# A change to a kernel

A Trainium2 kernel in raw Bass. Each change is traced through the code before it is run; then its result is given, and at the end why.

## The inputs

From the reference program:

~~~python
D_MODEL = 1024
BATCH = 1
SEQ = 256
DEPTH = 1
D_MIX = D_MODEL
ATTN_WIDTH = D_MIX // 2
N_DIFF_HEADS = 4
DIFF_HEAD_DIM = ATTN_WIDTH // (2 * N_DIFF_HEADS)
DIFF_V_DIM = 2 * DIFF_HEAD_DIM
ATTN_QK = N_DIFF_HEADS * 2 * DIFF_HEAD_DIM
POOL_WIDTH = D_MIX - ATTN_WIDTH
POOL_WINDOWS = (2, 4, 8, 16)
N_POOL_GROUPS = len(POOL_WINDOWS)
POOL_GROUP_DIM = POOL_WIDTH // N_POOL_GROUPS
D_IN_PROJ = 2 * ATTN_QK + ATTN_WIDTH + POOL_WIDTH
ROPE_THETA = 500000.0
ROPE_DIM = DIFF_HEAD_DIM // 4
Q_BLOCK = 128
N_EXPERTS = 32
TOP_K = 4
D_EXPERT = D_MODEL
SWIGLU_LIMIT = 7.0
SWIGLU_ALPHA = 1.702
MOE_BLOCK = 128
PLE_DIM = 256
EPS = 1e-6
N_Q_HEADS = 8
N_KV_HEADS = 2
GROUP = N_Q_HEADS // N_KV_HEADS
HEAD_DIM = 64
ROT_DIM = HEAD_DIM // 4
WINDOW = 128
ATTN_BLOCK = 128
ATTN_WIDTH_2 = N_Q_HEADS * HEAD_DIM
KV_WIDTH = N_KV_HEADS * HEAD_DIM
HGRN_HEADS = 4
HGRN_KEY_DIM = 128
HGRN_VAL_DIM = 128
HGRN_KEY_WIDTH = HGRN_HEADS * HGRN_KEY_DIM
HGRN_WIDTH = HGRN_HEADS * HGRN_VAL_DIM
def setup_inputs(seed=0):
    out = dict(first_inputs(seed))
    for name, value in second_inputs(seed + 1).items():
        if name != "x":
            out[name + "_2"] = value
    return out
def setup_inputs(seed=0):
    import zlib
    import numpy as np
    out = dict(_drawn_inputs(seed))
    spreads = {}
    factors = {'lam_k2': 5.372,
     'b_gate': 3.732,
     'b_up': 8.0,
     'b_down': 6.212,
     'ple_gate_norm': 6.747,
     'ple_post_norm': 5.24,
     'norm1_w_2': 4.134,
     'q_norm_w_2': 8.0,
     'k_norm_w_2': 7.299,
     'attn_sinks_2': 200.0,
     'hgrn_lower_bounds_2': 2.836,
     'hgrn_norm_w_2': 20.326,
     'b_router_group_2': 64.0,
     'b_router_expert_2': 64.0,
     'norm2_w_2': 8.0,
     'w_router_group_2': 3.638,
     'w_router_expert_2': 3.527,
     'w_gate_experts_2': 3.305,
     'w_up_experts_2': 3.115,
     'w_down_experts_2': 3.111}
    for name, (base, spread) in spreads.items():
        noise = np.random.default_rng([zlib.crc32(name.encode()), seed]).standard_normal(out[name].shape)
        drawn = base * np.exp(spread * noise) if base else spread * noise
        out[name] = __import__('jax').numpy.asarray(drawn.astype(out[name].dtype))
    for name, factor in factors.items():
        out[name] = (out[name] * factor).astype(out[name].dtype)
    return out
~~~

## The kernel

This version passes the check below. Parts that the changes do not touch are left out, as marked.

~~~python
import math
from contextlib import ExitStack
import numpy as np
import concourse.bass as bass
from concourse import mybir
from concourse.bass import ds
F32 = mybir.dt.float32
I32 = mybir.dt.int32
BF16 = mybir.dt.bfloat16
ALU = mybir.AluOpType
ACT = mybir.ActivationFunctionType
X = mybir.AxisListType.X
P = 128
T = 256
TT = T // P
# ... lines 16 to 19 left out
E = 32
CAP, CAP2 = 64, 32
# ... lines 22 to 24 left out
SLOTS = 6
SLOT = 4096
# ... lines 27 to 35 left out
def two_blocks(nc, w, out):
    ctx = ExitStack()
    sems = {}
    def sem(name):
        if name not in sems:
            sems[name] = ctx.enter_context(nc.semaphore(name))
        return sems[name]
    def sb(name, shape, dt=F32):
        return ctx.enter_context(nc.sbuf_tensor(name, shape, dt))
    with ctx:
# ... lines 46 to 50 left out
        Z = sb("Z", [P, TT, 4864])
        scr = sb("scr", [P, 9216])
        ps = ctx.enter_context(nc.psum_tensor("ps", [P, 8, 512], F32))
        ident = sb("ident", [P, P])
# ... lines 55 to 85 left out
        def bank(k):
            return ps[:, k, :]
# ... lines 88 to 108 left out
        act_g2, act_t2, act_h2 = (Z[:, 0, 4096 + P * k:4096 + P * (k + 1)] for k in range(3))
# ... lines 110 to 124 left out
        back = moe[:, 1640:1896]
        picked = moe[:, 1896:2408]
        hid = moe[:, 2408:2920]
# ... lines 128 to 137 left out
        X_DVE = {name: n + 1 for n, name in enumerate(("one_hot", "picked", "min", "clip", "prod", "hidden", "gated"))}
        X_ACT = {name: n + 1 for n, name in enumerate(("rows", "sigmoid", "hid", "y"))}
# ... lines 140 to 146 left out
        homes = [ring[:, s, :] for s in range(SLOTS)] + [scr[:, 0:SLOT], scr[:, SLOT:2 * SLOT], Z[:, 0, 0:SLOT], both_x[:, :]]
        def slot(s, c, n):
            return homes[s][:, 0:c * n].rearrange("p (c n) -> p c n", c=c)
# ... lines 150 to 168 left out
        PER = (6, 3)
        HOME = ((0, 1, 2, 3, 6, 7, 4, 5), (4, 5, 0, 1, 6, 7, 8, 2, 3))
        QUAD, TRIPLE = 4, 3
# ... lines 172 to 174 left out
        def place(k, u, i):
            return HOME[k][(PER[k] * u + i) % len(HOME[k])]
        def earlier_uses(k, u, i):
            return (PER[k] * u + i) // len(HOME[k])
# ... lines 179 to 197 left out
        LAST = ({"gate": 1, "up": 3, "down": 5}, {"gate_up": 1, "down": 2})
        NEXT = (["one_hot", "one_hot", "bias", "picked"], ["one_hot", "one_hot", "picked"])
        OWN = (["gated", "gated", "gate_min", "clip", "prod", "hidden", "hid"], ["gated", "gated", "prod", "hidden"])
        AHEAD = ("one_hot", "picked", "rows", "gathered", "turned")
        STEPS = {"act": ["rows", "sigmoid", "back", "hid", "y"], "pe": ["gathered", "turned", "back", "hid", "scattered"]}
# ... lines 203 to 209 left out
        def done_by(q, who, step):
            return sem(f"m_{who}_{step}" if q[0] == "m" else q + who)
        def after(eng, k, q, who, step, p):
            eng.wait_ge(done_by(q, who, step), count(k, q, who, step, p))
        def stage(eng, k, q, n, name):
            used = sem(f"used{k + 1}" if q[0] == "m" else f"over_used{k}")
            eng.wait_ge(used, n * PER[k] + (LAST[k][name] + 1))
# ... lines 217 to 245 left out
        rows_out = out[0].rearrange("(a p) n -> p a n", p=P)
        block = ctx.enter_context(nc.Block())
        @block.sync
        def _(sp):
# ... lines 250 to 252 left out
            for s, (src, c, n) in enumerate(front):
                per = c // FRONT_PIECES[s]
                for part in range(FRONT_PIECES[s]):
                    r = slice(part * per, (part + 1) * per)
                    sp.dma_start(slot(s, c, n)[:, r, :], src[:, r, :]).then_inc(sem("first_half") if s == part == 0 else full[s], 16)
# ... lines 258 to 276 left out
            def fill_first():
                for i, home, src in expert_loads(0, E - 1, 0):
                    if home < 4:
                        sp.wait_ge(sem("proj"), 2 * home + 2)
                    else:
                        sp.wait_ge(sem("mix_ready"), 4)
                    sp.dma_start(homes[home], src).then_inc(full[home], 16)
                for i, home, src in expert_loads(0, E - 2, 1):
                    if i < 2:
                        sp.wait_ge(sem("out1"), 2 * home - 6)
                    else:
                        sp.wait_ge(sem("used1"), i - 1)
                    sp.dma_start(homes[home], src).then_inc(full[home], 16)
                sp.wait_ge(sem("list"), 1)
                def fill_listed(p, u):
                    e = sp.value_load(lst[0:1, ds(p + ORDER, 1)], min_val=0, max_val=E - 1)
                    for i, home, src in expert_loads(0, e, u):
                        sp.wait_ge(sem("used1"), p * 6 + (i - 7))
                        sp.dma_start(homes[home], src).then_inc(full[home], 16)
# ... lines 296 to 300 left out
            def fill_second():
                for u in range(TRIPLE):
                    for i, home, src in expert_loads(1, u, u):
                        if home < SLOTS:
                            sp.wait_ge(sem("dense2"), last_use[home])
                        else:
                            sp.wait_ge(sem("mixed"), 4)
                        sp.dma_start(homes[home], src).then_inc(full[home], 16)
                def fill_expert(e, at, freed_by):
                    for i, home, src in expert_loads(1, e, at, lambda k, at, i: second_place(3 * at + i)[0]):
                        if home == ONCE:
# ... lines 312 to 314 left out
                        if at == E - 1 and i > 0:
                            half = SLOT // 2
                            sp.dma_start(homes[home][:, 0:half], src[:, 0:half]).then_inc(sem(f"last_half{i}"), 16)
                            sp.dma_start(homes[home][:, half:SLOT], src[:, half:SLOT]).then_inc(full[home], 16)
                        else:
                            sp.dma_start(homes[home], src).then_inc(full[home], 16)
# ... lines 321 to 324 left out
                        fill_expert(n * TRIPLE + (4 + u), 7 + u, lambda i: n * 9 + (3 * (4 + u) + i - 8))
                fill_expert(E - 1, E - 1, lambda i: 3 * (E - 1) + i - 8)
            def fill_leftover(k):
                sp.wait_ge(sem("list"), k + 1)
                n = sp.value_load(lst[0:1, 0:1], min_val=0, max_val=NLIST)
                with sp.If(n > 0):
                    with sp.Fori(0, n) as i:
                        e = sp.value_load(lst[0:1, ds(i + 1, 1)], min_val=0, max_val=E - 1)
# ... lines 333 to 339 stand in the diff
            fill_leftover(0)
            last_in_first = {HOME[0][i % 8]: i for i in range(6 * E - 8, 6 * E)}
            for i, ((src, c, n), _) in enumerate(middle):
                s = i % SLOTS
                if i < SLOTS:
                    sp.wait_ge(sem("used1"), last_in_first[s] + 1)
                else:
                    sp.wait_ge(sem("dense2"), middle[i - SLOTS][1])
                if i == ATTN_PIECE:
                    sp.dma_start(slot(s, c, n)[0:64], src[0]).then_inc(sem("attn_half"), 16)
                    sp.dma_start(slot(s, c, n)[64:P], src[1]).then_inc(full[s], 16)
                    continue
                sp.dma_start(slot(s, c, n), src).then_inc(full[s], 16)
            last_use = [max(x[1] for x in middle[s::SLOTS]) for s in range(SLOTS)]
# ... lines 354 to 362 stand in the diff
            def step(ins):
                ins.then_inc(sem("pool_chain"), 1)
                done[0] += 1
                pool.wait_ge(sem("pool_chain"), done[0])
            def select(view, op, fill, base, pattern, cm):
                step(pool.affine_select(out=view, in_=view, compare_op=op, fill=fill, base=base,
                                        pattern=pattern, channel_multiplier=cm))
            step(pool.memset(ident[:, :], 0.0))
            pool.affine_select(out=ident[:, :], in_=ident[:, :], compare_op=ALU.not_equal, fill=1.0, base=0,
                               pattern=[[-1, P]], channel_multiplier=1).then_inc(sem("ident"), 1)
# ... lines 373 to 389 left out
            for k in range(ROUNDS[1] - 1):
                pool.memset(thr[:, ROUNDS[0] - 1 + k:ROUNDS[0] + k], float(CAP2 * (k + 1)))
# ... lines 392 to 399 left out
            for s in range(2):
                v = poolM[:, s, :, s * P:(s + 1) * P]
                step(pool.tensor_tensor(v, v, ident[:, None, :].broadcast_to([P, 4, P]), ALU.subtract))
            pool.wait_ge(sem("ident"), 1)
            step(pool.tensor_tensor(sel[:, 0:E], ident[:, 0:E], ident[:, E:2 * E], ALU.add))
            for r in (2, 3):
                step(pool.tensor_tensor(sel[:, 0:E], sel[:, 0:E], ident[:, r * E:(r + 1) * E], ALU.add))
            step(pool.memset(sel[:, E:E + 1], 0.0))
            step(pool.tensor_tensor(sel2[:, :], ident[:, 0:36], ident[:, 64:100], ALU.add))
# ... lines 409 to 419 left out
            for part in range(3):
                rows96 = slice(0, E * (3 - part))
                last = pool.tensor_copy(bias_gu[rows96, :], bias_rest[rows96, :])
                if part < 2:
                    step(last)
                    rows96 = slice(0, E * (2 - part))
# ... lines 426 to 445 left out
        def _(act):
# ... lines 447 to 492 left out
            for a in range(TT):
                act.wait_ge(sem("qk_turned"), 2 * a + 1)
                act.copy(qkT[:, 0:4, a * P:(a + 1) * P],
                         bank(4 + 2 * a).rearrange("p (g t) -> p g t", g=4)).then_inc(sem("q_copied"), 1)
            act.wait_ge(sem("pooled"), 1)
            for g in range(2):
                act.copy(poolT[:, 2 * g:2 * g + 2, :], bank(2 + g).rearrange("p (g t) -> p g t", g=2)).then_inc(sem("pool_copied"), 1)
# ... lines 500 to 511 left out
            for a in range(TT):
                act.wait_ge(sem("mix_turned"), a + 1)
                act.copy(xT[:, 4:8, a * P:(a + 1) * P],
                         bank(2 + a).rearrange("p (g t) -> p g t", g=4)).then_inc(sem("mix_copied_act"), 1)
            act.wait_ge(sem("w_turned"), 2)
            act.copy(wT[:, 4:8, :], bank(7).rearrange("p (g q) -> p g q", g=4)).then_inc(sem("w_copied_act"), 1)
# ... lines 518 to 520 left out
            act.copy(xT[:, 0:4, P:2 * P], bank(7).rearrange("p (g t) -> p g t", g=4)).then_inc(sem("mix_copied_act"), 1)
            def experts(k, ready):
                norm((F_NORM, N2_NORM)[k], ready)
                act.wait_ge(sem("partial"), k + 1)
                act.copy(parts[k], bank(4)[:, 0:T]).then_inc(sem("partial_copied"), 1)
# ... lines 526 to 534 left out
                if k == 0:
                    act.wait_ge(sem("gates_turned"), 1)
                    act.copy(gates_T, bank(7)[0:E, 0:T]).then_inc(sem("gates_copied"), 1)
                def sigmoid(q, p, n):
                    if k == 0:
                        after(act, k, q, "dve", "gate_min", p)
                        act.activation(act_t, act_g, ACT.Sigmoid, scale=1.702).then_inc(done_by(q, "act", "sigmoid"), 1)
                    else:
                        stage(act, k, q, n, "gate_up")
                        act.activation(act_t2, bank(4)[:, 0:P], ACT.Sigmoid).then_inc(done_by(q, "act", "sigmoid"), 1)
                def leave_back(q, p):
                    after(act, k, q, "pe", "back", p)
                    act.copy(back, bank(7)[:, 0:T]).then_inc(done_by(q, "act", "back"), 1)
                def leave_hid(q, p):
                    after(act, k, q, "pe", "hid", p)
                    lo, n = ((T, T), (0, P))[k]
                    act.copy(hid[:, lo:lo + n], bank(7)[:, T:T + n]).then_inc(done_by(q, "act", "hid"), 1)
                def leave_y(q, p, n):
                    stage(act, k, q, n, "down")
                    act.copy(y[:, 0:(512, 256)[k]], bank((7, 5)[k])[:, 0:(512, 256)[k]]).then_inc(done_by(q, "act", "y"), 1)
                def leave_rows(q, p):
                    after(act, k, q, "pe", "gathered", p)
                    act.copy(rows[k], bank(6)[:, 0:(512, 256)[k]]).then_inc(done_by(q, "act", "rows"), 1)
                q = f"m{k}_"
                leave_rows(q, 0)
                if k == 0:
                    def chained(p):
                        sigmoid(q, p, p)
                        leave_back(q, p)
                        leave_rows(q, p + 1)
                        leave_hid(q, p)
                        leave_y(q, p, p)
# ... lines 567 to 569 left out
                    act.copy(pT, bank(5).rearrange("p (c t) -> p c t", c=2)).then_inc(sem("p_copied"), 1)
# ... lines 571 to 580 left out
                    act.copy(rows[0][:, 0:256], bank(6)[:, 0:256]).then_inc(sem("x_act"), 1)
                    sigmoid(q, p, p)
# ... lines 583 to 585 left out
                    leave_hid(q, p)
                    act.wait_ge(sem("x_pe"), X_PE["hid"])
                    act.copy(x_hid, bank(6)[:, 0:256]).then_inc(sem("x_act"), 1)
                    act.wait_ge(sem("x_pe"), X_PE["down"])
                    act.copy(y[:, 0:512], bank(7)).then_inc(done_by(q, "act", "y"), 1)
                    leave_rows(q, p + 1)
                    act.wait_ge(sem("used1"), 6 * p + 6)
                    act.copy(x_back, bank(5)[:, 256:512])
                    for t in range(4):
                        r, c = 64 * (t // 2), 256 * (t % 2)
                        last = act.copy(x_y[r:r + 32, c:c + 256], bank(5)[32 * t:32 * (t + 1), 0:256])
                    last.then_inc(sem("x_act"), 1)
                    with act.Fori(EXTRA_AT + 1, E) as p:
                        chained(p)
                else:
                    with act.Fori(0, E - 1) as p:
                        sigmoid(q, p, p)
                        leave_back(q, p)
# ... lines 604 to 618 stand in the diff
                        sigmoid(q, p, p)
                        leave_back(q, p)
                        leave_hid(q, p)
                        leave_y(q, p, p)
# ... lines 623 to 633 stand in the diff
            def leave_gate(b):
                a, n = b // 2, b % 2
                act.wait_ge(sem("dense2"), b + 1)
                act.activation(xs[:, a, 512 * n:512 * (n + 1)], bank(b), ACT.Sigmoid, scale=rstd[:, a:a + 1]).then_inc(sem("ple_gate"), 1)
            for b in range(4):
                leave_gate(b)
            norm(N1_NORM, lambda a: act.wait_ge(sem("embedded"), 2 * a + 2))
            act.wait_ge(sem("rstd"), 3)
            def leave(i):
# ... lines 643 to 656 left out
                ins.then_inc(sem("d2_copied"), 1)
# ... lines 658 to 669 left out
            act.wait_ge(sem("d2_copied"), 8)
# ... lines 671 to 688 left out
            for b in (1, 3):
                act.wait_ge(sem("mix_turned"), 4 + b + 1)
                act.copy(xT[:, 4:8, (b // 2) * P:(b // 2 + 1) * P],
# ... lines 692 to 694 left out
        def _(dve):
# ... lines 696 to 843 left out
            def experts(k):
# ... lines 845 to 908 left out
                def choose(q, r):
                    for a in range(TT):
                        ts(one_hot[:, a, 0:CAPS[k]], iota[:, 0:CAPS[k]], rank[:, a, ds(r, 1)], rstd[:, a:a + 1],
                           ALU.is_equal, ALU.mult)\
                            .then_inc(done_by(q, "dve", "one_hot"), 1)
                def choose_bias(q, e):
                    if k == 0:
                        dve.tensor_copy(pick_bias, sel[:, ds(e, 1)].broadcast_to([P, CAP])).then_inc(done_by(q, "dve", "bias"), 1)
                def gather(q, p):
                    after(dve, k, q, "pe", "turned", p)
                    c = (4, 2)[k]
                    by_chunk = dict(c=c, j=DC // c)
                    tt(picked[:, 0:DC * CAPS[k]].rearrange("p (c j s) -> p c j s", **by_chunk),
                       bank(6)[:, 0:DC * CAPS[k]].rearrange("p (c j s) -> p c j s", **by_chunk),
                       gcol[:, (F_NORM, N2_NORM)[k], :].rearrange("p (j c) -> p c j", **by_chunk)[:, :, :, None]
                       .broadcast_to([P, c, DC // c, CAPS[k]]), ALU.mult).then_inc(done_by(q, "dve", "picked"), 1)
                def gate(q, p, e, r):
                    for a in range(TT):
                        ts(gated[:, a].rearrange("p (j s) -> p j s", s=CAPS[k]),
                           iota[:, None, 0:CAPS[k]].broadcast_to([P, P // CAPS[k], CAPS[k]]), rank[:, a, ds(r, 1)],
                           gat[:, a, ds(e, 1)], ALU.is_equal, ALU.mult).then_inc(done_by(q, "dve", "gated"), 1)
                def activate(q, p, n, ready=None):
                    ready = ready or (lambda name: stage(dve, k, q, n, name))
                    if k == 0:
                        ready("gate")
                        ts(act_g, bank(4), 7.0, None, ALU.min).then_inc(done_by(q, "dve", "gate_min"), 1)
                        ready("up")
                        ts(act_h, bank(5), 7.0, -7.0, ALU.min, ALU.max).then_inc(done_by(q, "dve", "clip"), 1)
                        after(dve, k, q, "dve", "gate_min", p)
                        after(dve, k, q, "dve", "clip", p)
                        stt(out=act_h, in0=act_h, scalar=1.0, in1=act_g, op0=ALU.add, op1=ALU.mult)\
                            .then_inc(done_by(q, "dve", "prod"), 1)
                        after(dve, k, q, "dve", "prod", p)
                        after(dve, k, q, "act", "sigmoid", p)
                        tt(act_h, act_h, act_t, ALU.mult).then_inc(done_by(q, "dve", "hidden"), 1)
                    else:
                        after(dve, k, q, "act", "sigmoid", p)
                        tt(act_g2, act_t2, bank(4)[:, 0:P], ALU.mult).then_inc(done_by(q, "dve", "prod"), 1)
                        after(dve, k, q, "dve", "prod", p)
                        tt(act_h2, act_g2, bank(4)[:, P:2 * P], ALU.mult)\
                            .then_inc(done_by(q, "dve", "hidden"), 1)
                def leave(q, p):
                    if k == 0:
                        after(dve, k, q, "pe", "hid", p)
                        dve.tensor_copy(hid[:, 0:T], bank(5)[:, 0:T]).then_inc(done_by(q, "dve", "hid"), 1)
                q = f"m{k}_"
# ... lines 955 to 1013 left out
                if k == 0:
# ... lines 1015 to 1025 left out
                    def chained_with_extra(p):
# ... lines 1027 to 1031 left out
                        for a in range(TT):
                            ins = ts(one_hot[:, a, 0:CAP2], iota[:, 0:CAP2], rank[:, a, ds(r, 1)], rstd[:, a:a + 1],
# ... lines 1034 to 1037 left out
                        x_done(tt(x_picked.rearrange("p (c j s) -> p c j s", **by_chunk),
                                  bank(6)[:, 0:256].rearrange("p (c j s) -> p c j s", **by_chunk),
                                  gcol[:, F_NORM, :].rearrange("p (j c) -> p c j", **by_chunk)[:, :, :, None]
                                  .broadcast_to([P, 2, 4, CAP2]), ALU.mult))
# ... lines 1042 to 1050 left out
                        dve.wait_ge(sem("x_act"), X_ACT["sigmoid"])
                        x_done(tt(x_h, x_h, x_t, ALU.mult))
                        choose_bias(q, next_e)
                        after(dve, 0, q, "pe", "back", p)
# ... lines 1055 to 1060 left out
                        dve.wait_ge(sem("x_pe"), X_PE["back"])
# ... lines 1062 to 1078 left out
                    after(dve, k, q, "dve", "picked", E)
                else:
                    def chained(p, ahead=True):
                        gate(q, p, p, p)
                        if ahead:
                            choose(q, p + 1)
                        activate(q, p, p)
                        if ahead:
                            gather(q, p + 1)
                    with dve.Fori(0, E - 1) as p:
# ... lines 1089 to 1097 stand in the diff
                        choose(q, r)
                        choose_bias(q, e)
                        gather(q, p)
                        gate(q, p, e, r)
                        activate(q, p, p)
# ... lines 1103 to 1111 stand in the diff
            def moe_sum(b):
                tt(half(h, b), bank(b), half(h, b), ALU.add).then_inc(sem("moe_out"), 1)
            def leave_turned_2(k, b):
                a, n = b // 2, b % 2
                dve.wait_ge(sem("norm_turned"), 4 * k + b + 1)
                tt(xT[:, 4 * n:4 * n + 4, a * P:(a + 1) * P], bank(4 + b).rearrange("p (c t) -> p c t", c=4),
                   gchunk[:, k, 4 * n:4 * n + 4, None].broadcast_to([P, 4, P]), ALU.mult).then_inc(sem("norm_xT"), 1)
# ... lines 1119 to 1147 left out
            for a in range(TT):
                ts(diag[:, a, :], ident[:, :], rstd[:, a:a + 1], None, ALU.mult).then_inc(sem("diag"), 1)
            dve.wait_ge(sem("scale_row"), 1)
            step(dve.tensor_copy(scale_row, bank(7)[:, 0:T]))
            dve.wait_ge(sem("d2_copied"), 4)
# ... lines 1153 to 1243 left out
            for a in range(TT):
                dve.wait_ge(sem("products"), a + 1)
                tt(by_tile[:, :, a, :], bank(2 + a).rearrange("p (n t) -> p n t", n=4),
                   ident[:, None, :].broadcast_to([P, 4, P]), ALU.mult).then_inc(sem("chosen_A"), 1)
# ... lines 1248 to 1288 left out
            def first_branch(b):
                a, n = b // 2, b % 2
                dve.wait_ge(sem("dense2"), 25 + b)
                r = slice(512 * n, 512 * (n + 1))
# ... lines 1293 to 1300 left out
            def second_branch(b):
                a, n = b // 2, b % 2
                dve.wait_ge(sem("dense2"), 29 + b)
                r = slice(512 * n, 512 * (n + 1))
# ... lines 1305 to 1318 left out
        def _(pe):
# ... lines 1320 to 1323 left out
            pe.wait_ge(sem("ident"), 1)
# ... lines 1325 to 1327 left out
            def project_in(j):
                u, a = j // 2, j % 2
                pe.wait_ge(sem("norm_xT"), 2 * a + 2)
                pe.wait_ge(*((full[u], 16) if j else (sem("first_half"), 16)))
# ... lines 1332 to 1437 left out
            def experts(k):
# ... lines 1439 to 1475 left out
                def gather_rows(q, p):
# ... lines 1477 to 1483 left out
                    last.then_inc(done_by(q, "pe", "gathered"), 1)
                def turn_rows(q, p):
# ... lines 1486 to 1489 left out
                    last.then_inc(done_by(q, "pe", "turned"), 1)
                def halves(dst, lhsT, rhs, start):
                    for j in range(2):
                        last = pe.matmul(dst[CAP * j:CAP * (j + 1)], lhsT, rhs(j), start=start, stop=True,
                                         skip_group_check=True)
# ... lines 1495 to 1509 left out
                def gate_up(q, p, where, filled, freed, second_half=None, between=None):
                    if k == 0:
                        gate_up_bias(q, p)
                        for s in range(4):
                            if s == 2 and between:
                                between()
                            gate_up_slot(s, where, filled).then_inc(freed, 1)
                        return
                    after(pe, k, q, "dve", "picked", p)
                    for s in range(2):
                        if s == 1 and between:
                            between()
                        filled(s)
                        v = slot(where(s), DC, 512)
                        for c in range(DC):
                            if c == DC // 2 and second_half:
                                second_half(s)
                            chunk = 4 * (c % 2) + c // 2
                            for t in range(4):
                                last = pe.matmul(bank(4)[CAP2 * t:CAP2 * (t + 1), P * s:P * (s + 1)],
                                                 picked[:, chunk * CAP2:(chunk + 1) * CAP2], v[:, c, t:512:4],
                                                 start=c == 0, stop=True, skip_group_check=True)
                        last.then_inc(freed, 1)
                def back_turn(q, p):
# ... lines 1534 to 1536 left out
                    last.then_inc(done_by(q, "pe", "back"), 1)
                def hid_turn(q, p):
                    after(pe, k, q, "dve", "hidden", p)
                    for c in range(HC[0] if k == 0 else 0):
                        dst = bank(5)[:, c * P:(c + 1) * P] if c < HC[k] - 2 else bank(7)[:, T + c % 2 * P:T + (c % 2 + 1) * P]
                        last = pe.transpose(dst, act_h[:, c:FF[k] // 2:HC[k]], ident[:, :])
                    if k == 1:
                        last = pe.transpose(bank(7)[:, T:T + P], act_h2, ident[:, :])
                    last.then_inc(done_by(q, "pe", "hid"), 1)
                def down(q, p, where, filled, freed, second_half=None):
                    after(pe, k, q, "act", "hid", p)
                    if k == 1:
                        filled(2)
                        v = slot(where(2), 4, 1024)
                        for j in range(4):
                            if j == 2 and second_half:
                                second_half(2)
                            for t in range(4):
                                last = pe.matmul(bank(5)[CAP2 * t:CAP2 * (t + 1), 0:T], hid[:, CAP2 * j:CAP2 * (j + 1)],
                                                 v[:, j, T * t:T * (t + 1)], start=j == 0, stop=True, skip_group_check=True)
                        last.then_inc(freed, 1)
                        return
                    after(pe, k, q, "dve", "hid", p)
                    for g in range(2):
                        down_slot(g, where, filled).then_inc(freed, 1)
# ... lines 1562 to 1568 left out
                def scatter(q, p):
                    after(pe, k, q, "act", "back", p)
                    after(pe, k, q, "act", "y", p)
                    if k == 0:
                        for a in range(TT):
                            for j in range(2):
                                last = pe.matmul(bank(2 * a + j), back[CAP * j:CAP * (j + 1), a * P:(a + 1) * P],
                                                 y[CAP * j:CAP * (j + 1), :], start=False, stop=True, skip_group_check=True)
                    else:
                        for i in range(2 * 4):
                            t, a = i % 4, i // 4
                            r = slice(CAP2 * t, CAP2 * (t + 1))
                            last = pe.matmul(bank(t)[:, 256 * a:256 * (a + 1)], back[r, a * P:(a + 1) * P],
                                             y[r, 0:T], start=False, stop=True, skip_group_check=True)
                    last.then_inc(done_by(q, "pe", "scattered"), 1)
                def rest(q, p, where, filled, freed):
                    after(pe, k, q, "act", "back", p)
                    hid_turn(q, p)
                    down(q, p, where, filled, freed)
                    scatter(q, p)
                def main(n, u):
                    def where(i):
                        return place(0, u, i)
                    def filled(i):
                        home, per_round = where(i), PER[0] * QUAD // len(HOME[0])
                        pe.wait_ge(full[home], n * (16 * per_round) + 16 * (earlier_uses(0, u, i) + 1 + FULL0[0][home]))
                    return where, filled, sem("used1")
                def main2(e, n=0):
                    def where(i):
                        return second_place(3 * e + i)[0]
                    def filled(i):
                        home, earlier = second_place(3 * e + i)
                        pe.wait_ge(full[home], n * 16 + 16 * (earlier + 1 + FULL0[1][home]))
                    return where, filled, sem("used2")
                q = f"m{k}_"
# ... lines 1604 to 1625 left out
                if k == 0:
                    def chained(p, n, u, prev):
                        gate_up(q, p, *main(n, u), between=None if prev is not None else list_rounds)
                        if prev is not None:
                            scatter(q, prev)
                        back_turn(q, p)
                        gather_rows(q, p + 1)
                        after(pe, k, q, "act", "back", p)
                        hid_turn(q, p)
                        turn_rows(q, p + 1)
                        down(q, p, *main(n, u))
                    def x_gate_up(s):
                        v, out = slot(place(0, EXTRA_AT % QUAD, s), 4, 1024), 256 * (s // 2)
                        for c in range(4):
                            cc = 4 * (s % 2) + c
                            chunk = 4 * (cc % 2) + cc // 2
                            for t in range(4):
                                last = pe.matmul(bank(6)[32 * t:32 * (t + 1), out:out + 256], x_picked[:, 32 * chunk:32 * (chunk + 1)],
                                                 v[:, c, t:1024:4], start=False, stop=True, skip_group_check=True)
                        return last
                    def x_bias(i):
                        for t in range(4):
                            pe.matmul(bank(6)[32 * t:32 * (t + 1), 256 * i:256 * (i + 1)], pick_bias[:, 0:32],
                                      bias_gu[:, D * i + t:D * (i + 1):4], start=True, stop=True, skip_group_check=True)
                    def chained_with_extra(p):
                        where, filled, freed = main(p // QUAD, p % QUAD)
                        pe.wait_ge(sem("x_dve"), X_DVE["one_hot"])
                        for a in range(TT):
                            for j in range(4):
                                last = pe.matmul(bank(6)[32 * j:32 * (j + 1), 0:256].rearrange("p (q c) -> p q c", c=2),
                                                 one_hot[:, a, 0:32], h[:, a, :].rearrange("p (q c) -> p q c", c=DC)[:, :, 2 * j:2 * (j + 1)],
                                                 start=a == 0, stop=a == TT - 1, skip_group_check=True)
                        last.then_inc(sem("x_pe"), 1)
                        gate_up_bias(q, p)
                        gate_up_slot(0, where, filled)
                        pe.wait_ge(sem("x_act"), X_ACT["rows"])
                        for c in range(2):
                            last = pe.transpose(bank(6)[:, c * P:(c + 1) * P], rows[0][:, c:256:2], ident[:, :])
                        last.then_inc(sem("x_pe"), 1)
                        gate_up_slot(1, where, filled).then_inc(sem("x_pe"), 1)
                        pe.wait_ge(sem("x_dve"), X_DVE["picked"])
                        x_bias(0)
                        x_gate_up(0).then_inc(freed, 1)
                        x_gate_up(1).then_inc(freed, 1)
                        gate_up_slot(2, where, filled)
                        x_bias(1)
                        x_gate_up(2).then_inc(freed, 1)
                        gate_up_slot(3, where, filled).then_inc(sem("x_pe"), 1)
                        x_gate_up(3).then_inc(freed, 1)
                        scatter(q, p - 1)
                        back_turn(q, p)
                        after(pe, k, q, "act", "back", p)
                        hid_turn(q, p)
                        after(pe, k, q, "act", "hid", p)
                        after(pe, k, q, "dve", "hid", p)
                        down_slot(0, where, filled)
                        pe.wait_ge(sem("x_dve"), X_DVE["hidden"])
                        for j in range(2):
                            last = pe.transpose(bank(6)[:, j * P:(j + 1) * P], x_h[:, j * P:(j + 1) * P], ident[:, :])
                        last.then_inc(sem("x_pe"), 1)
                        down_slot(1, where, filled).then_inc(sem("x_pe"), 1)
                        pe.wait_ge(sem("x_act"), X_ACT["hid"])
                        gather_rows(q, p + 1)
                        pe.wait_ge(sem("x_dve"), X_DVE["gated"])
                        for a in range(TT):
                            last = pe.transpose(bank(5)[:, T + a * P:T + (a + 1) * P], gated[:, a], ident[:, :])
                        last.then_inc(sem("x_pe"), 1)
                        for g in range(2):
                            v = slot(where(4 + g), 4, 1024)
                            for c in range(4):
                                for t in range(4):
                                    last = pe.matmul(bank(5)[32 * t:32 * (t + 1), 0:256], x_hid[:, g * P + 32 * c:g * P + 32 * (c + 1)],
                                                     v[:, c, 256 * t:256 * (t + 1)], start=g == 0 and c == 0, stop=True, skip_group_check=True)
                            last.then_inc(freed, 1)
                            if g == 0:
                                turn_rows(q, p + 1)
                        scatter(q, p)
                        pe.wait_ge(sem("x_act"), X_ACT["y"])
                        gate_up(q, p + 1, *main((p + 1) // QUAD, (p + 1) % QUAD))
                        for a in range(TT):
                            for j in range(2):
                                pe.matmul(bank(2 * a + j), x_back[64 * j:64 * j + 32, a * P:(a + 1) * P], x_y[64 * j:64 * j + 32, :],
                                          start=False, stop=True, skip_group_check=True)
                        back_turn(q, p + 1)
                        gather_rows(q, p + 2)
                        after(pe, k, q, "act", "back", p + 1)
                        hid_turn(q, p + 1)
                        turn_rows(q, p + 2)
                        down(q, p + 1, *main((p + 1) // QUAD, (p + 1) % QUAD))
# ... lines 1715 to 1722 left out
                    for a in range(TT):
                        for j in range(2):
                            pe.matmul(bank(2 * a + j), gates_T[:, a * P:(a + 1) * P], bias_dn[:, 512 * j:512 * (j + 1)],
                                      start=False, stop=True, skip_group_check=True)
# ... lines 1727 to 1729 left out
                    for c in range(2):
                        for a in range(TT):
                            last = pe.transpose(bank(5)[:, c * T + a * P:c * T + (a + 1) * P], p_tok[:, a, c:256:2], ident[:, :])
# ... lines 1733 to 1750 left out
                    scatter(q, E - 1)
                else:
                    def chained(p, prev, *weights):
                        gate_up(q, p, *weights, between=None if prev is not None else list_rounds)
                        if prev is not None:
                            scatter(q, prev)
                        back_turn(q, p)
                        gather_rows(q, p + 1)
                        after(pe, k, q, "act", "back", p)
                        hid_turn(q, p)
                        turn_rows(q, p + 1)
                        down(q, p, *weights)
# ... lines 1763 to 1766 left out
                            chained(n * TRIPLE + u, n * TRIPLE + (u - 1), *main2(u, n))
                    where, whole, freed = main2(E - 1)
                    def first_half(i):
                        if i == 0:
                            whole(0)
                        else:
                            pe.wait_ge(sem(f"last_half{i}"), 16)
# ... lines 1774 to 1793 stand in the diff
                        gather_rows(q, p)
                        turn_rows(q, p)
                        gate_up(q, p, where, filled, freed)
                        back_turn(q, p)
                        rest(q, p, where, filled, freed)
            experts(0)
            def dense(dst, lhs, rhs, nc_):
                for c in range(nc_):
# ... lines 1802 to 1805 left out
            def turn_half(k, b, who):
                a, n = b // 2, b % 2
                pe.wait_ge(sem(who), b + 1)
                for i in range(4):
                    last = pe.transpose(bank(4 + b)[:, i * P:(i + 1) * P], h[:, a, 512 * n + i * P:512 * n + (i + 1) * P], ident[:, :])
                last.then_inc(sem("norm_turned"), 1)
            def ple_gate(b):
# ... lines 1813 to 1815 left out
                v = slot(n, DC, 512)
                dense(bank(b), tile(a), lambda c: v[:, c, :], DC).then_inc(sem("dense2"), 1)
            turn_half(G_NORM, 0, "moe_out")
            turn_half(G_NORM, 1, "moe_out")
            ple_gate(0)
            turn_half(G_NORM, 2, "moe_out")
            turn_half(G_NORM, 3, "moe_out")
# ... lines 1823 to 1828 left out
            def copied(i):
                if 4 <= i < 8:
                    return sem("hq_scaled"), i - 3
                return sem("d2_copied"), i + 1 if i < 4 else i - 3
            def project(i, between=None):
# ... lines 1834 to 1839 left out
                (_, _, n), _ = middle[m]
                v = slot(m % SLOTS, DC, n)
# ... lines 1842 to 1865 left out
            for a in range(TT):
                for i in range(4):
                    last = pe.transpose(bank(4 + a)[:, i * P:(i + 1) * P], Z[:, a, i * P:(i + 1) * P], ident[:, :])
                last.then_inc(sem("qk_turned"), 1)
            for a in range(TT):
                last = pe.transpose(bank(6)[:, a * P:(a + 1) * P], Z[:, a, 512:640], ident[:, :])
# ... lines 1872 to 1875 left out
            for i in range(4):
                for kv in range(2):
                    r = slice(64 * kv, 64 * kv + 64)
# ... lines 1879 to 1881 left out
            for half in range(2):
# ... lines 1883 to 1885 left out
                for i in range(2):
                    for kv in range(2):
                        r = slice(64 * kv, 64 * kv + 64)
# ... lines 1889 to 1918 left out
            def turn_p(ks):
                for k in ks:
# ... lines 1921 to 1927 left out
                    for i in range(4):
                        src = sA0[:, g0 + i, :] if k < 2 else sA1[:, g0 + i, (k // 2 - 1) * P:(k // 2) * P]
                        last = pe.transpose(bank(4 + k % 4)[:, i * P:(i + 1) * P], src, ident[:, :])
# ... lines 1931 to 1947 left out
            for a in range(TT):
                for kt in range(a + 1):
                    for kv in range(2):
                        g = 8 * (a + kt) + 4 * kv
                        last = pe.matmul(bank(6 + a)[64 * kv:64 * (kv + 1), :].rearrange("p (i q) -> p i q", i=4),
                                         Z[:, kt, 640 + 64 * kv:704 + 64 * kv], pT2[:, g:g + 4, :],
                                         start=kt == 0, stop=kt == a, skip_group_check=True)
# ... lines 1955 to 1962 left out
            for a in range(TT):
                for n in range(4):
                    out_o, v_n = bank(6 + a)[:, n * P:(n + 1) * P], slice(768 + n * P, 768 + (n + 1) * P)
# ... lines 1966 to 1971 left out
            pe.wait_ge(sem("d2_copied"), 16)
            pe.wait_ge(sem("branch_copied"), 2)
            v_a, v_h = slot(12 % SLOTS, 4, 1024), slot(13 % SLOTS, 4, 1024)
# ... lines 1975 to 1980 left out
            for a in range(TT):
                pe.wait_ge(sem("branch_ready"), a + 1)
                for c in range(4):
                    last = pe.transpose(bank(4 + a)[:, c * P:(c + 1) * P], o2[:, 512 * a + c:512 * (a + 1):4], ident[:, :])
# ... lines 1985 to 2038 left out
~~~

## The check

Each version is built for the chip and then run in the instruction-level simulator with its race detector on. The run must end, and the outputs must be finite and agree with the reference within bounds. A version can fail by a data race, a semaphore race, a deadlock, NaN or inf, wrong values, a read of memory that it has not written, or a refusal by the build. The simulator fills memory that was never written with NaN and refuses most reads of bytes that still belong to an earlier tile. The race detector takes semaphore waits and drains, with what follows from them, as order. Queue order serves between TensorE's matmuls and transposes, except in the row-tile case below; on another engine it does not order a compute instruction's write after an earlier compute instruction's read, whatever the distance. It also counts as data races, when nothing orders them, two engines on one PSUM bank and 32-partition quadrant, reads included; two matmuls from different row tiles of one tiling mode into one bank and quadrant; and two Pool instructions in which different Q7 cores both read or both write the same 16 partitions, the cores being counted from each operand's start partition. A wait on an engine's compute instruction covers its earlier compute instructions. Most reads of SBUF or PSUM bytes last written under another tensor's name are refused, padding included.

## Change 1, to the kernel above

~~~diff
--- before.py
+++ after.py
@@ -333,7 +333,7 @@
                         sp.wait_ge(sem(f"over_used{k}"), i * PER[k])
                         sp.wait_ge(sem(f"used{k + 1}"), PER[k] * E)
                         for i_piece, home, src in expert_loads(k, e, 0):
-                            sp.dma_start(homes[home], src).then_inc(sem(f"over_full{k}_{i_piece}"), 16)
+                            sp.dma_start(homes[home], src).then_inc(sem(f"over_full{k}"), 16)
                     sp.wait_ge(sem(f"over_used{k}"), n * PER[k])
                     sp.sem_inc(sem("over_left"), 1)
             fill_first()
@@ -354,9 +354,10 @@
             fill_second()
             fill_leftover(1)
             for b in range(2):
-                sp.wait_ge(sem("moe_out"), 5 + b)
-                sp.dma_start(rows_out[:, :, T * b:T * (b + 1)], h[:, :, T * b:T * (b + 1)]).then_inc(sem("stored"), 16)
-            sp.wait_ge(sem("stored"), 16 * 4)
+                sp.wait_ge(sem("out_copied_dve"), b + 1)
+                sp.wait_ge(sem("out_copied_act"), b + 1)
+                sp.dma_start(rows_out[:, :, 2 * T * b:2 * T * (b + 1)], h[:, :, 2 * T * b:2 * T * (b + 1)]).then_inc(sem("stored"), 16)
+            sp.wait_ge(sem("stored"), 16 * 2)
         @block.gpsimd
         def _(pool):
             done = [0]
@@ -604,15 +605,18 @@
                         leave_rows(q, p + 1)
                         leave_hid(q, p)
                         leave_y(q, p, p)
+                    sigmoid(q, E - 1, E - 1)
                     leave_back(q, E - 1)
-                    sigmoid(q, E - 1, E - 1)
                     leave_hid(q, E - 1)
-                    leave_y(q, E - 1, E - 1)
+                    act.wait_ge(sem("down_part"), 1)
+                    act.copy(y[0:P // 2, 0:T], bank(5)[0:P // 2, 0:T]).then_inc(sem("y_part"), 1)
+                    stage(act, k, q, E - 1, "down")
+                    act.copy(y[P // 2:P, 0:T], bank(5)[P // 2:P, 0:T]).then_inc(done_by(q, "act", "y"), 1)
                 act.wait_ge(sem("list"), k + 1)
                 n = act.value_load(lst[0:1, 0:1], min_val=0, max_val=NLIST)
-                if k == 1:
-                    after(act, k, q, "pe", "scattered", E - 1)
                 with act.If(n > 0):
+                    if k == 1:
+                        after(act, k, q, "pe", "scattered", E - 1)
                     with act.Fori(0, n) as p:
                         q = f"o{k}_"
                         leave_rows(q, p)
@@ -623,11 +627,13 @@
                         if k == 1:
                             after(act, k, q, "pe", "scattered", p)
                 if k == 1:
-                    for b in range(2, 4):
-                        act.copy(h[:, :, T * b:T * (b + 1)], bank(b).rearrange("p (a n) -> p a n", a=TT)).then_inc(sem("d2_copied"), 1)
-                    for b in range(2, 4):
-                        act.wait_ge(sem("d2_copied"), 15 + b)
-                        act.dma_start(rows_out[:, :, T * b:T * (b + 1)], h[:, :, T * b:T * (b + 1)]).then_inc(sem("stored"), 16)
+                    q = "m1_"
+                    for b in (1, 3):
+                        if b == 1:
+                            act.wait_ge(sem("scattered_part"), 1)
+                        else:
+                            after(act, k, q, "pe", "scattered", E - 1)
+                        act.copy(h[:, :, T * b:T * (b + 1)], bank(b).rearrange("p (a n) -> p a n", a=TT)).then_inc(sem("out_copied_act"), 1)
             experts(0, lambda a: act.wait_ge(sem("residual"), 3 + a))
             norm(G_NORM, lambda a: act.wait_ge(sem("moe_out"), 2 * a + 2))
             act.wait_ge(sem("rstd"), 2)
@@ -1089,9 +1095,12 @@
                         chained(p)
                     chained(E - 1, False)
                 n = dve.value_load(lst[0:1, 0:1], min_val=0, max_val=NLIST)
-                after(dve, k, q, "pe", "scattered", E - 1)
+                if k == 0:
+                    after(dve, k, q, "pe", "scattered", E - 1)
                 q = f"o{k}_"
                 with dve.If(n > 0):
+                    if k == 1:
+                        after(dve, k, "m1_", "pe", "scattered", E - 1)
                     with dve.Fori(0, n) as p:
                         e = dve.value_load(lst[0:1, ds(p + 1, 1)], min_val=0, max_val=E - 1)
                         r = dve.value_load(lst[0:1, ds(p + 17, 1)], min_val=0, max_val=ROUNDS[k] * E - 1)
@@ -1103,9 +1112,13 @@
                         leave(q, p)
                         after(dve, k, q, "pe", "scattered", p)
                 if k == 1:
-                    for b in range(2):
+                    for b in (0, 2):
+                        if b == 0:
+                            dve.wait_ge(sem("scattered_part"), 1)
+                        else:
+                            after(dve, k, "m1_", "pe", "scattered", E - 1)
                         dve.tensor_copy(h[:, :, T * b:T * (b + 1)], bank(b).rearrange("p (a n) -> p a n", a=TT))\
-                            .then_inc(sem("moe_out"), 1)
+                            .then_inc(sem("out_copied_dve"), 1)
             experts(0)
             def half(v, b):
                 return v[:, b // 2, 512 * (b % 2):512 * (b % 2) + 512]
@@ -1774,20 +1787,44 @@
                     def second_half(i):
                         if i > 0:
                             whole(i)
+                    gate_up(q, E - 1, where, first_half, freed, second_half)
                     scatter(q, E - 2)
                     back_turn(q, E - 1)
-                    gate_up(q, E - 1, where, first_half, freed, second_half)
+                    hid_turn(q, E - 1)
+                    after(pe, k, q, "act", "hid", E - 1)
+                    v = slot(where(2), 4, 1024)
+                    def down_part(t, j):
+                        return pe.matmul(bank(5)[CAP2 * t:CAP2 * (t + 1), 0:T], hid[:, CAP2 * j:CAP2 * (j + 1)],
+                                         v[:, j, T * t:T * (t + 1)], start=j == 0, stop=True, skip_group_check=True)
+                    first_half(2)
+                    for j in range(2):
+                        for t in range(4):
+                            down_part(t, j)
+                    second_half(2)
+                    for pair_of in range(2):
+                        for j in range(2, 4):
+                            for t in range(2 * pair_of, 2 * pair_of + 2):
+                                last = down_part(t, j)
+                        last.then_inc(freed if pair_of else sem("down_part"), 1)
                     after(pe, k, q, "act", "back", E - 1)
-                    hid_turn(q, E - 1)
-                    down(q, E - 1, where, first_half, freed, second_half)
-                    scatter(q, E - 1)
+                    for pair_of in range(2):
+                        if pair_of == 0:
+                            pe.wait_ge(sem("y_part"), 1)
+                        else:
+                            after(pe, k, q, "act", "y", E - 1)
+                        for a in range(TT):
+                            for t in range(2 * pair_of, 2 * pair_of + 2):
+                                r = slice(CAP2 * t, CAP2 * (t + 1))
+                                last = pe.matmul(bank(t)[:, 256 * a:256 * (a + 1)], back[r, a * P:(a + 1) * P],
+                                                 y[r, 0:T], start=False, stop=True, skip_group_check=True)
+                        last.then_inc(done_by(q, "pe", "scattered") if pair_of else sem("scattered_part"), 1)
                 pe.wait_ge(sem("list"), k + 1)
                 n = pe.value_load(lst[0:1, 0:1], min_val=0, max_val=NLIST)
                 q = f"o{k}_"
                 with pe.If(n > 0):
                     with pe.Fori(0, n) as p:
                         def filled(s):
-                            pe.wait_ge(sem(f"over_full{k}_{s}"), 16 * (p + 1))
+                            pe.wait_ge(sem(f"over_full{k}"), 16 * PER[k] * (p + 1))
                         freed = sem(f"over_used{k}")
                         def where(i):
                             return place(k, 0, i)
~~~

### Trace

1. The hunks in order.
- H1 (SP, `fill_leftover`): the per-piece `over_full{k}_{i_piece}` become one `over_full{k}`.
- H2 (SP tail): two stores of `h` columns 0:512 and 512:1024, behind `out_copied_dve` and `out_copied_act`; `stored` target 64 becomes 32.
- H3 (ACT, k=1, expert 31): `sigmoid` before `leave_back`; the `y` copy from bank 5 splits by partition halves (`down_part`, `y_part`); the `scattered` wait moves inside `If`.
- H4 (ACT tail): copies banks 1 and 3 into `h` behind `scattered_part` and `scattered`; the ACT stores and `d2_copied` waits go.
- H5 (DVE): for k=1 the `scattered` wait moves inside `If`.
- H6 (DVE tail): copies banks 0 and 2; increments `out_copied_dve` in place of `moe_out`.
- H7 (PE, k=1, expert 31): `gate_up` moves ahead of `scatter(E-2)` and `back_turn`; a wait on ACT `back` before `hid_turn` goes; down and scatter split in pairs.
- H8 (PE leftover): `filled(s)` waits `over_full{k} >= 16*PER[k]*(p+1)`.

2. H1 and H8: can different increments meet the shared wait? k=0, PER=6: trip 0 waits 96, trip 1 waits 192, trip n-1 waits 96n. k=1: 48, 96, 48n. SP trip i first waits `over_used{k} >= i*PER[k]`. PE gives `freed` six times per trip for k=0 (four in `gate_up`, two in `down`), three for k=1, each on a matmul behind `filled`. So trip 1's DMAs issue only after PE passed the wait for 96, and only trip 0's six DMAs can sum to it. The Trainium skill, DMA: Bandwidth & Descriptors, warns that a later DMA's early completions can fill a shared count; here the wait asks the full sum and no later DMA is in flight. Closed by the `over_used` line.

3. H7, bank 4 and `picked`: `gate_up(31)` used to follow `scatter(30)`, which waits ACT `y(30)`. It now follows `down(30)`, which waited ACT `hid(30)`, behind PE `hid(30)`, behind DVE `hidden(30)`. That instruction is the last reader of bank 4, and it follows `prod(30)`, which waited ACT `sigmoid(30)`. `picked(31)` is waited inside `gate_up`. The order equals `chained`, and this chain holds it.

4. H7, bank 5: `down_part` for 31 overwrites what ACT `leave_y(30)` read. `scatter(q, E - 2)` waits `after(pe, k, q, "act", "y", p)` and still precedes it. Ordered.

5. H7, the dropped `after(pe, k, q, "act", "back", E - 1)` before `hid_turn`. `back_turn(31)` feeds `bank(7)[:, 0:T]`, since ACT `leave_back` runs `act.copy(back, bank(7)[:, 0:T])`. `hid_turn` for k=1 writes `bank(7)[:, T:T + P]`, columns 256:384, all 128 partitions. The Trainium skill, PSUM — Partial Sum Buffer, states that two engines on one bank and quadrant collide even on disjoint columns. Does another wait order the ACT read before the transpose?

6. `hid_turn` keeps one wait, `after(pe, k, q, "dve", "hidden", p)`. DVE `hidden(31)` waits `prod(31)`, which waits ACT `sigmoid(31)`. In the old ACT order `leave_back(31)` preceded `sigmoid(31)`, so this chain also covered the read. H3 swaps them: ACT now runs `sigmoid(31)`, `leave_back(31)`, `leave_hid(31)`. A wait on `sigmoid` covers earlier ACT instructions only. The DVE chain for 31 (`chained(E - 1, False)`: `gate`, `activate`) prints no wait on ACT `back`. The waits in the body of `back_turn` likely stand ahead of its own transposes, and there they cannot wait ACT `back(31)`, which depends on them. The remaining PE wait on ACT `back(31)` stands after the down matmuls. In the other direction, `leave_back(31)` waits only PE `back(31)`, earlier than the transpose. So the ACT read of bank 7 columns 0:256 and the PE write of columns 256:384 share all four quadrants with no order either way. Expert 31 of k=1 runs unconditionally, so the race exists on every input.

7. H3 and H7, split down on bank 5. After `second_half(2)`, pair 0 runs j=2,3 for t=0,1 (partitions 0:64) and increments `down_part`; pair 1 runs t=2,3 (partitions 64:128) and increments `used2`. ACT's first copy reads partitions 0:64, quadrants 0 and 1, while PE writes quadrants 2 and 3: different quadrants. `start=j == 0` fires per quadrant only in the first loop. The second copy waits `used2 >= 31*3 + 3 = 96`, reached by pair 1's last matmul, one `freed` for down as before. The first `y` write follows `scatter(30)`'s read through `down_part`, a later PE instruction. Both halves close.

8. Split scatter. Pair 0 waits `y_part` and reads `y[0:64]`, `back[0:64]`, writing banks 0 and 1; pair 1 waits ACT `y(31)` and writes banks 2 and 3. Row tile t writes bank t only. `back` is waited just ahead. ACT's second `y` write covers partitions 64:128, disjoint from pair 0's reads. `scattered` still gets one increment for expert 31. No conflict found here.

9. H4 and H6, the tail with n=0. DVE reads bank 0 and ACT bank 1 behind `scattered_part >= 1`; PE's pair 1 touches banks 2 and 3 only. Bank 2 (DVE) and bank 3 (ACT) wait `scattered(31)`. `h` columns: DVE 0:256 and 512:768, ACT 256:512 and 768:1024, disjoint. With n>0 both engines wait `o1_` `scattered(p)` at the end of each trip, so the copies follow the last leftover scatter. PE reads of `h` in `gather_rows` precede `scattered_part` in PE order. The start partitions 0 and 64 of the new copies are quadrant starts, all fp32.

10. H5 and the moved ACT wait: inside `If`, both wait `m1_` `scattered(31)` before touching `gated`, `back` or `y`. ACT's `q` is still `m1_` there, as `q = f"o{k}_"` is set inside the loop body afterwards. Without the branch, step 9's waits serve.

11. H2: store 0 needs `out_copied_dve >= 1` and `out_copied_act >= 1` (banks 0, 1, columns 0:512); store 1 needs 2 and 2 (banks 2, 3). Two DMAs give 32, and the wait asks the full 32. No printed line waits `moe_out` above 4 or `d2_copied` above 16 any more.

12. Deadlock check for expert 31: PE `gate_up` needs DVE `picked(31)` from trip 30; ACT `sigmoid` needs `used2 >= 95`, given by `gate_up`; `back_turn` needs `gated(31)`, issued before `activate` on DVE (its wait lines are left out); ACT `leave_back`, `leave_hid`, then `down_part` follow PE's order. No cycle appears.

13. Weighing. The shared semaphore, the quadrant split of bank 5 and the tail copies each close on a quoted wait. The bank 7 pair of step 6, ACT's `leave_back(31)` read against PE's `hid_turn(31)` transpose, has no order on any schedule, and nothing fails before it. The forecast is a data race reported as a PSUM bank conflict on bank 7.

Verdict before the run: it fails with a data race (chance of passing: 5 in 100).

### Result

The version failed with a data race.

~~~text
PsumBankConflict: PSUM bank conflict (core 0): Activation READ(ps) and the earlier PE WRITE(ps) both use PSUM bank 7, partitions 0-31, and nothing orders them: the earlier instruction is PE instruction #6371 and engine Activation is only synchronized with PE instructions through #6370.
Prior Instruction I-6753 :  PE Matmult wait:S[m_dve_hidden]>=64 out=[dt.float32@ps_set+3840:[[4096, 128], [1, 128]]] in=[dt.float32@ident_set:[[128, 128], [1, 128]], dt.float32@Z_set+4352:[[9728, 128], [1, 128]]] start_tensor_calc=True stop_tensor_calc=True is_transpose=True tile_size=(128, 128) tile_position=(0, 0)  update:S[m_pe_hid]++1
Current Instruction I-1241 : ACT TensorCopy wait:S[m_pe_back]>=64 out=[dt.float32@Z_set+6504:[[9728, 128], [1, 256]]] in=[dt.float32@ps_set+3584:[[4096, 128], [1, 256]]]  update:S[m_act_back]++1
~~~

## Trying a fix

Step 6 found it. Offsets 3840 and 3584 are bank 7 columns 256 and 0: PE's transpose to `m_pe_hid` against ACT's `leave_back(31)` read. ACT waits only `m_pe_back>=64`, which covers PE through #6370. PE needs its ACT `back` wait before `hid_turn`; this keeps H3's order.

~~~diff
--- before.py
+++ after.py
@@ -1791,4 +1791,5 @@
                     scatter(q, E - 2)
                     back_turn(q, E - 1)
+                    after(pe, k, q, "act", "back", E - 1)
                     hid_turn(q, E - 1)
                     after(pe, k, q, "act", "hid", E - 1)
@@ -1807,5 +1808,4 @@
                                 last = down_part(t, j)
                         last.then_inc(freed if pair_of else sem("down_part"), 1)
-                    after(pe, k, q, "act", "back", E - 1)
                     for pair_of in range(2):
                         if pair_of == 0:
~~~

The moved wait puts ACT's read of bank 7 before PE's transpose, and it still precedes the scatter that reads `back`. ACT `back(31)` needs only `gate_up` and `back_turn` of expert 31, both earlier on PE, so no cycle arises. No count changes. The remaining risk is a second fault in the split down, the split scatter or the tail copies, which the first report hid; their printed waits appear to close. Chance of passing: 88 in 100.

The patched version passed the check.

The pass confirms that ordering ACT's `leave_back(31)` before `hid_turn` clears the fault with the split down, split scatter and tail copies kept; no hunk was tested alone, and nothing ran on a chip. The patch cures, giving up H7's earlier transpose. Running `leave_back` before `sigmoid` again would serve too, at H3's cost. The forecast's "needs only" leaves out DVE's `gated`, which `back_turn` transposes, likely behind an unprinted wait.

## Why change 1 failed

The rule comes from the Trainium skill, PSUM — Partial Sum Buffer: two engines on one bank and quadrant collide even on disjoint columns. Before the change, a direct wait on ACT `back` stood ahead of `hid_turn`, and ACT's old order covered the read through `sigmoid`, `prod` and `hidden`. On a chip (not run), the same skill page says an overlap in time raises `PSUM_COLLISION` and mostly gives the reader wrong data.

The trace in hindsight. Steps 5 and 6 decided it and hold: they named the bank, both instructions of the pair and the two lost orderings.

At least four places rested on left-out lines. Step 6 argued about the unprinted body of `back_turn`; the message settles it, showing no order between the pair. Step 2 counted `freed` for k=0 through `gate_up_slot` and `down_slot` and took their `filled` waits as given. Step 9 took the reads of `h` in `gather_rows` as given, and its body is left out. Its sentence that those reads precede `scattered_part` holds only with n=0: the leftover trips call `gather_rows` later, and there the `o1_` `scattered` waits order the copies after the reads. Step 12 relied on `back_turn`'s unprinted waits.

The trace named no second fault, and none showed after the repair. The patched version keeps the shared `over_full{k}`, the split down, the split scatter and the tail copies, so the checker accepts those on these inputs. The output does not show whether n was above 0 there, so the pass alone does not show that the shared `over_full{k}` was exercised.

To carry over. When a change drops a wait or swaps two instructions on one engine, list every PSUM bank and quadrant that two engines access, reads included and whatever the columns, and find the waits that order each pair. Of its engine's compute instructions, a wait on one covers only that one and the earlier ones, so a swap can remove an indirect order.
